# A change to a kernel

A Trainium2 kernel in Tile. Each change is traced through the code before it is run; then its result is given, and at the end why.

## The inputs

From the reference program:

~~~python
D_MODEL = 1024
BATCH = 1
SEQ = 512
DEPTH = 2
HEAD_DIM = 64
MIX_WIDTH = D_MODEL
A_HEADS = 4
DIFF_QK_DIM = HEAD_DIM // 2
DIFF_V_DIM = HEAD_DIM
B_HEADS = 6
C_HEADS = 6
DILATED_PATTERNS = ((128, 1), (512, 4), (2048, 16))
Q_BLOCK = 128
ROPE_THETA = 10000.0
D_FF = 2816
CONV_WIDTH = 3
NORM_EPS = 1e-6
SUBLN_EPS = 1e-5
FORGET_BIAS_INIT = 4.0
A_Q = A_HEADS * 2 * DIFF_QK_DIM
A_K = A_HEADS * 2 * DIFF_QK_DIM
A_V = A_HEADS * DIFF_V_DIM
B_W = B_HEADS * HEAD_DIM
C_W = C_HEADS * HEAD_DIM
IN_COLS = A_Q + A_K + A_V + 3 * B_W + 3 * C_W + C_HEADS
kernel_name = 'hybrid_diff_dilated_fox_block'
_drawn_inputs = setup_inputs
def setup_inputs(seed: int = 0) -> dict:
    key = jax.random.key(seed)
    ks = jax.random.split(key, 18)
    f32 = jnp.float32
    n = jax.random.normal
    return {
        'x': n(ks[0], (BATCH, SEQ, D_MODEL), f32),
        'c': n(ks[1], (BATCH, D_MODEL), f32),
        'w_mod': n(ks[2], (DEPTH, D_MODEL, 6 * D_MODEL), f32) * (0.5 * D_MODEL ** -0.5),
        'b_mod': n(ks[3], (DEPTH, 6 * D_MODEL), f32) * 0.02,
        'g_attn': 1.0 + 0.02 * n(ks[4], (DEPTH, D_MODEL), f32),
        'w_in': n(ks[5], (DEPTH, D_MODEL, IN_COLS), f32) * D_MODEL ** -0.5,
        'diff_lambda': n(ks[6], (DEPTH, 4, DIFF_QK_DIM), f32) * 0.1,
        'subln_g': 1.0 + 0.02 * n(ks[7], (DEPTH, DIFF_V_DIM), f32),
        'forget_bias': FORGET_BIAS_INIT + 0.5 * n(ks[8], (DEPTH, C_HEADS), f32),
        'w_out': n(ks[9], (DEPTH, MIX_WIDTH, D_MODEL), f32) * MIX_WIDTH ** -0.5,
        'g_mlp': 1.0 + 0.02 * n(ks[10], (DEPTH, D_MODEL), f32),
        'w_up': n(ks[11], (DEPTH, D_MODEL, 2 * D_FF), f32) * D_MODEL ** -0.5,
        'conv_w': n(ks[12], (DEPTH, CONV_WIDTH, D_FF), f32) * CONV_WIDTH ** -0.5,
        'conv_b': n(ks[13], (DEPTH, D_FF), f32) * 0.02,
        'w_down': n(ks[14], (DEPTH, D_FF, D_MODEL), f32) * D_FF ** -0.5,
        'g_final': 1.0 + 0.02 * n(ks[15], (D_MODEL,), f32),
    }
def setup_inputs(seed=0):
    import zlib
    import numpy as np
    out = dict(_drawn_inputs(seed))
    spreads = {}
    factors = {'g_attn': 8.0,
     'diff_lambda': 8.0,
     'subln_g': 8.0,
     'forget_bias': 3.026,
     'g_mlp': 6.97,
     'conv_b': 8.0,
     'g_final': 2.853}
    for name, (base, spread) in spreads.items():
        noise = np.random.default_rng([zlib.crc32(name.encode()), seed]).standard_normal(out[name].shape)
        drawn = base * np.exp(spread * noise) if base else spread * noise
        out[name] = jnp.asarray(drawn.astype(out[name].dtype))
    for name, factor in factors.items():
        out[name] = (out[name] * factor).astype(out[name].dtype)
    return out
~~~

## The kernel

This version passes the check below. Parts that the changes do not touch are left out, as marked.

~~~python
import math
from contextlib import ExitStack
import concourse.bass as bass
import concourse.tile as tile
from concourse import mybir
from concourse._compat import with_exitstack
F32 = mybir.dt.float32
F32R = mybir.dt.float32r
AF = mybir.ActivationFunctionType
ALU = mybir.AluOpType
AX = mybir.AxisListType
SEQ = 512
DM = 1024
DEPTH = 2
DFF = 2816
KC = DM // 128
FC = DFF // 128
NCONST = 1408
VZ = 262
ORDER = [(k, "AABBBCCC".index(k) + int(n)) for k, n in "B0 B1 A0 C0 A1 C1 B2 C2".split()]
QKB = 14
C_CM, C_BM, C_ID, C_TRI, C_BLK = 0, 512, 1024, 1152, 1280
# ... lines 23 to 48 left out
):
    nc = tc.nc
    PS = bass.MemoryType.PSUM
    V, A, T, G = nc.vector, nc.scalar, nc.tensor, nc.gpsimd
    const = ctx.enter_context(tc.tile_pool(name="const", bufs=1))
    xp = ctx.enter_context(tc.tile_pool(name="xp", bufs=1))
    hs = ctx.enter_context(tc.tile_pool(name="hs", bufs=28))
    rawp = ctx.enter_context(tc.tile_pool(name="rawp", bufs=3))
    wp = ctx.enter_context(tc.tile_pool(name="wp", bufs=2))
    mrp = ctx.enter_context(tc.tile_pool(name="mrp", bufs=2))
    tp = ctx.enter_context(tc.tile_pool(name="tp", bufs=4))
    sp = ctx.enter_context(tc.tile_pool(name="sp", bufs=1))
    sm = ctx.enter_context(tc.tile_pool(name="sm", bufs=8))
    mm = ctx.enter_context(tc.tile_pool(name="mm", bufs=3, space=PS))
    ps_s = ctx.enter_context(tc.tile_pool(name="ps_s", bufs=2, space=PS))
    ps_t = ctx.enter_context(tc.tile_pool(name="ps_t", bufs=2, space=PS))
    ps_o = ctx.enter_context(tc.tile_pool(name="ps_o", bufs=1, space=PS))
    def tmp(name, tag):
        if tag == "rp":
            return rpp[0].tile([128, SEQ], F32, tag=tag, name=name, bufs=4)
        return tp.tile([128, SEQ], F32, tag=tag, name=name, bufs=4)
    rpp = [None]
    ropep = [None]
    aux = []
    def tick():
        for g in list(aux):
            if next(g, StopIteration) is StopIteration:
                aux.remove(g)
    def drain(gens):
        while any(g in aux for g in gens):
            tick()
    cst = const.tile([128, NCONST], F32, name="cst")
    ident = cst[:, C_ID:C_ID + 128]
    tri = cst[:, C_TRI:C_TRI + 128]
    ones = const.tile([128, 128], F32, name="ones")
    blk = cst[:, C_BLK:C_BLK + 128]
    scb = const.tile([128, 1024], F32, name="scb")
    eps = const.tile([128, 2], F32, name="eps")
    x = xp.tile([128, KC, SEQ], F32, name="x")
    gA = const.tile([128, DEPTH, KC], F32, name="gA")
    gM = const.tile([128, DEPTH, KC], F32, name="gM")
    gF = const.tile([128, KC], F32, name="gF")
    bm = const.tile([128, DEPTH, 48], F32, name="bm")
    cw = const.tile([128, DEPTH, 3, FC], F32, name="cw")
    cb = const.tile([128, DEPTH, FC], F32, name="cb")
    sg = const.tile([128, DEPTH], F32, name="sg")
    fb = const.tile([128, DEPTH, 6], F32, name="fb")
    lpt = []
    modc = const.tile([128, DEPTH, 48], F32, name="modc")
    scl = const.tile([128, DEPTH, 2, KC], F32, name="scl")
    nlam = const.tile([128, DEPTH], F32, name="nlam")
    plan = []
    for l in range(DEPTH):
        def qkv(idx, at="wp"):
            p = ORDER[idx][1]
            return [(wqk[l, 2 * p], 1024, at), (wqk[l, 2 * p + 1], 1024, at)]
        plan += qkv(0, "pt") + [(wvz[l, 0], 4 * VZ, "wp"), (wvz[l, 1], 4 * VZ, "wp")]
        for idx in range(8):
            if idx < 7:
                plan += qkv(idx + 1)
            if idx < 6:
                plan += [(wv[l, idx // 2, idx % 2], 1024, "wp")]
        nout = 5
        for m in range(nout):
            plan += [(wout[l, m], 896, "wp")]
        plan += [(woutl[l], 1024, "pt")]
        for m in range(nout, 8):
            plan += [(wout[l, m], 896, "wp" if m < 7 else "pt")]
        for c in range(FC):
            if c in SCH:
                plan += [((wup[l, 2 * c + 1], wup[l, 2 * c]), f, "st") for f in range(7)]
            else:
                plan += [(wup[l, j], 1024, "wx" if j == 2 else "wp") for j in (2 * c, 2 * c + 1)]
        for m in range(KC):
            for b in range(0, FC, 8):
                n = min(8, FC - b)
                plan += [(wdown[l, m, :, 128 * b:128 * (b + n)], 128 * n, "wp" if m < 7 else "hs" if n == 8 else "wx")]
    class Weights:
        def __init__(self):
            self.raw, self.w = {}, {}
            self.nd = self.nh = self.nl = self.nu = 0
            self.pt = None
            self.loads, self.live, self.sums, self.tags, self.wx = [], set(), {}, {}, None
            for i, (src, n, at) in enumerate(plan):
                if at != "st":
                    self.loads.append((i, src, n))
                elif n == 0:
                    self.loads += [(i, s, 1024) for s in src]
        def dma(self, upto):
            while self.nd < len(self.loads) and self.loads[self.nd][0] < upto:
                i, src, n = self.loads[self.nd]
                old = self.nd - 3
                if old in self.live and "st" in (plan[i][2], plan[self.loads[old][0]][2]):
                    return
                t = rawp.tile([128, 4 * VZ], F32, tag="raw", name="raww")
                nc.sync.dma_start(out=t[:, 0:n], in_=src)
                self.raw.setdefault(i, []).append((self.nd, t))
                self.live.add(self.nd)
                self.nd += 1
        def form(self, i):
            f = plan[i][1]
            if f == 0:
                self.dma(i + 1)
            (nu, up), (ng, gate) = self.raw[i - f]
            a11, a12, a21, a22 = gate[:, 0:512], gate[:, 512:1024], up[:, 0:512], up[:, 512:1024]
            s = self.sums
            def add(name, a, b):
                s[name] = tmp(name, "ev")
                V.tensor_tensor(out=s[name], in0=a, in1=b, op=ALU.add)
            if f == 1:
                add("s3", a11, a21)
            elif f == 2:
                add("s1", a21, a22)
                add("s2", s["s1"], a11)
            elif f == 6:
                add("s4", a12, s["s2"])
            src = (lambda: a11, lambda: s["s3"], lambda: s["s2"], lambda: a22, lambda: s["s1"], lambda: a12,
                   lambda: s["s4"])[f]()
            tag = min(("wx", "whi", "wlo"), key=self.held().count)
            if tag == "wx":
                t = self.wx.tile([128, 1024], F32R, tag="wx", name="wst", bufs=2)
            else:
                t = wp.tile([128, 4 * VZ], F32R, tag=tag, name="wst")
            self.tags[i] = (tag,)
            A.activation(out=t[:, 0:512], in_=src, func=AF.Copy)
            V.tensor_tensor(out=t[:, 512:1024], in0=src, in1=t[:, 0:512].bitcast(F32), op=ALU.subtract)
# ... lines 175 to 180 left out
        def hi(self, upto):
            while self.nh < min(upto, len(plan)):
# ... lines 183 to 188 left out
                self.dma(i + 1)
                if at == "pt" and self.pt is None:
                    return
                res = []
# ... lines 193 to 197 left out
                else:
                    if at == "wp":
                        h = wp.tile([128, 4 * VZ], F32R, tag="whi", name="whi")
                        lo = wp.tile([128, 4 * VZ], F32R, tag="wlo", name="wlo")
                    elif at == "wx":
                        h, lo = (self.wx.tile([128, 1024], F32R, tag="wx", name="wxd", bufs=2) for _ in range(2))
                    else:
                        t = self.pt.tile([128, 2, 1024], F32R, tag="vv", name="wv", bufs=2)
# ... lines 206 to 215 left out
                if self.nh <= i:
                    return
                if plan[i][2] == "st":
                    self.nl += 1
                    continue
                n, raw = self.raw.pop(i)[0]
                self.live.discard(n)
                for c, m, h, lo in self.w[i]:
                    V.tensor_tensor(out=lo[:, 0:m], in0=raw[:, c:c + m], in1=h[:, 0:m].bitcast(F32), op=ALU.subtract)
                self.nl += 1
        def use(self):
            i = self.nu
            self.lo(i + 1)
            self.nu += 1
            res = self.w.pop(i)
            if plan[i][2] == "st":
                return res
            def cols(c0, c1):
                for c, m, h, lo in res:
                    if c <= c0 < c + m:
                        return h[:, c0 - c:c1 - c], lo[:, c0 - c:c1 - c]
            return cols
        def held(self):
            res = []
            for i in range(self.nu - 2, self.nh):
                if i == self.nu - 2 and plan[i][2] != "st":
                    continue
                res += self.tags.get(i, {"wp": ("whi", "wlo"), "wx": ("wx", "wx")}.get(plan[i][2], ()))
            return res
        def step(self):
            i = self.nh
            if i >= len(plan) or self.nl < i:
                return False
            held = self.held()
            if plan[i][2] == "st":
                return min(held.count(t) for t in ("wx", "whi", "wlo")) < 2
            return plan[i][2] == "wp" and held.count("whi") < 2 and held.count("wlo") < 2
        def pump(self, q):
            if any(p[2] == "st" for p in plan[self.nu - 2:self.nu + 3]):
                if q == 0:
                    self.dma(self.nu + 9)
                elif q in (1, 2) and self.step():
                    self.lo(self.nh + 1)
                return
            if q == 0:
                self.dma(self.nu + 2)
            elif q == 1:
                self.hi(self.nu + 1)
            elif q == 2:
                self.lo(self.nu + 1)
    W = Weights()
    def mod_load(l, ci, q=nc.sync):
        raw = mrp.tile([128, 1024], F32, tag="raw", name="rawm")
        q.dma_start(out=raw, in_=wmod[l, ci])
        return raw
    def mod_gen2(units):
        raws = [mod_load(*u, G) for u in units[:2]]
        for _ in range(4):
            yield
        for n, (l, u) in enumerate(units):
            g = mod_stream(l, u, raws[n])
            for i in range(MODY):
                with tc.high_priority(offset=-200), tc.issue_after(anchor[0]):
                    next(g, None)
                    if i == 2 and n + 2 < len(units):
                        raws.append(mod_load(*units[n + 2], G))
                yield
    def mod_stream(l, ci, raw=None):
        part, m = divmod(ci, 8)
        if raw is None:
            raw = mod_load(l, ci)
            yield
        dst = modc[:, l, ci:ci + 1]
        V.tensor_tensor_reduce(out=raw, in0=raw, in1=scb, scale=1.0, scalar=bm[:, l, ci:ci + 1],
                               op0=ALU.mult, op1=ALU.add, accum_out=dst)
        yield
        yield
        yield
        if m < 7:
            return
        c = slice(8 * part, 8 * part + 8)
        if part in (1, 4):
            g = gA if part == 1 else gM
            V.scalar_tensor_tensor(out=scl[:, l, part // 4, :], in0=modc[:, l, c], scalar=1.0,
                                   in1=g[:, l, :], op0=ALU.add, op1=ALU.mult)
    def mod_gen(units, off):
        for l, u in units:
            g = mod_stream(l, u)
            while True:
                with tc.high_priority(offset=-off), (tc.issue_after(anchor[0]) if anchor[0] else ExitStack()):
                    if next(g, StopIteration) is StopIteration:
                        break
                yield
    def split_gen(src, hi, lo):
        A.activation(out=hi, in_=src, func=AF.Copy)
        yield
        V.tensor_tensor(out=lo, in0=src, in1=hi.bitcast(F32), op=ALU.subtract)
        yield
    def pair_tiles(pool, tag, name):
        hi = pool.tile([128, SEQ], F32R, tag=tag, name=name + "h")
        lo = pool.tile([128, SEQ], F32R, tag=tag, name=name + "l")
        return hi, lo
    def mm3(ps, w, rhs, first, last, c=slice(0, SEQ), lo_last=False):
        T.matmul(ps[:, c], w[0], rhs[0][:, c], start=first, stop=False, skip_group_check=True)
        if lo_last:
            T.matmul(ps[:, c], w[1], rhs[0][:, c], start=False, stop=False, skip_group_check=True)
            T.matmul(ps[:, c], w[0], rhs[1][:, c], start=False, stop=last, skip_group_check=True)
            return
        T.matmul(ps[:, c], w[0], rhs[1][:, c], start=False, stop=False, skip_group_check=True)
        T.matmul(ps[:, c], w[1], rhs[0][:, c], start=False, stop=last, skip_group_check=True)
    def feat_q(ps, w, act, first=True, last=True, k0=0):
        n = len(act)
        for k in range(n):
            mm3(ps, w(128 * (k0 + k), 128 * (k0 + k) + 128), act[k], first and k == 0, last and k == n - 1)
            W.pump(k)
            yield
    ss = {}
    anchor = [None, None]
    gate = [None]
    last_silu = [None]
    H0, H1 = slice(0, 64), slice(64, 128)
    HALVES = (slice(0, SEQ // 2), slice(SEQ // 2, SEQ))
    ALL = slice(0, SEQ)
    def sq_add(k, c=ALL):
        if k == 0:
            ss["acc"] = tmp("sqacc", "e")
            A.activation(out=ss["acc"], in_=x[:, k, :], func=AF.Square)
        else:
            sq = tmp("sq", "ev")
            A.activation(out=sq[:, c], in_=x[:, k, c], func=AF.Square)
            V.tensor_tensor(out=ss["acc"][:, c], in0=ss["acc"][:, c], in1=sq[:, c], op=ALU.add)
    def rstd_part(r, c=ALL, ps=None, load=True):
        if ps is None:
            ps = ps_t.tile([128, SEQ], F32, tag="pt", name="ssps")
            T.matmul(ps[:, c], ones, ss["acc"][:, c], start=True, stop=True)
        if c.start == 0 and load:
            with tc.issue_after(last_silu[0]):
                ss["pre"] = A.preload_act_table_set("natural_log_exp_and_others").ins
        with tc.issue_after(ss["pre"]):
            A.activation(out=r[:, c], in_=ps[:, c], func=AF.Ln, bias=eps[:, 0:1], scale=1.0 / DM)
        A.activation(out=r[:, c], in_=r[:, c], func=AF.Exp, scale=-0.5)
    def h_part(h, l, which, k, r, c=ALL, ps=False):
        if len(h) == k:
            h.append(pair_tiles(hs, "hs", "h"))
        hi, lo = h[k]
        t = (mm, ps_t)[k % 2].tile([128, SEQ], F32, tag=("mm", "pt")[k % 2], name="ht") if ps else tmp("ht", "e")
        sh = modc[:, l, 24 * which + k:24 * which + k + 1]
        V.scalar_tensor_tensor(out=t[:, c], in0=x[:, k, c], scalar=scl[:, l, which, k:k + 1], in1=r[:, c],
                               op0=ALU.mult, op1=ALU.mult)
        anchor[1] = A.activation(out=hi[:, c], in_=t[:, c], func=AF.Identity, bias=sh, scale=1.0).ins
        anchor[0] = V.scalar_tensor_tensor(out=lo[:, c], in0=t[:, c], scalar=sh, in1=hi[:, c].bitcast(F32),
                                           op0=ALU.add, op1=ALU.subtract).ins
    def norm_start(l, which, n):
        h, r = [], tmp("rstd", "e")
        rstd_part(r, HALVES[0], load=(which == 0))
        for k in range(n):
            h_part(h, l, which, k, r, HALVES[0])
        return h, r
    def gated_add(l, part, m, ps, c=ALL):
        g = modc[:, l, 8 * part + m:8 * part + m + 1]
        ins = V.scalar_tensor_tensor(out=x[:, m, c], in0=ps[:, c], scalar=g, in1=x[:, m, c], op0=ALU.mult, op1=ALU.add).ins
        sq_add(m, c)
        gate[0] = ins
    class Init:
        pass
    def load_rope(kind):
        t = ropep[0].tile([128, 2, SEQ], F32, tag="rope", name="rope")
        nc.sync.dma_start(out=t, in_=rope["AB".index(kind)].rearrange("c p t -> p c t"))
        return t
    def attn_init(l, unit=None, ps0=None, nst=None):
        st = Init()
        h, r = nst or ([], ps_o.tile([128, SEQ], F32, tag="o", name="rstd"))
        st.h = h
        n0 = len(h)
        st.qps = [ps_s.tile([128, SEQ], F32, tag="s", name="qkps") for _ in range(2)]
        ws = []
        def q_part(k, c):
            first, last = k == 0, k == KC - 1
            for j in range(2):
                mm3(st.qps[j], ws[j](128 * k, 128 * k + 128), h[k], first, last, c, unit is None and c is HALVES[1])
        for half, c in enumerate(HALVES if unit is None else (ALL,)):
            if half or nst is None:
                rstd_part(r, c, ps0)
            for k in range(KC):
# ... lines 400 to 405 left out
                q_part(k, c)
                if half == 1 and k in (1, 3, 5):
                    W.pump(k // 2)
        return st
    def prep():
        lp = lpt[0]
        for l in range(DEPTH):
            lam_init = 0.8 - 0.6 * math.exp(-0.3 * l)
            V.tensor_scalar(out=sg[:, l:l + 1], in0=sg[:, l:l + 1], scalar1=1.0 - lam_init, scalar2=None, op0=ALU.mult)
            pr = sm.tile([128, 2, 32], F32, tag="lam", name="pr", bufs=1)
            V.tensor_tensor(out=pr, in0=lp[:, l, 0::2, :], in1=lp[:, l, 1::2, :], op=ALU.mult)
            sd = sm.tile([128, 2], F32, tag="lam2", name="sd", bufs=1)
# ... lines 418 to 422 left out
    def layer_attn(l, ap, mods, st, rt0):
# ... lines 424 to 428 left out
        def v_post(q, cols):
            vv = vvs[q]
            for t in range(2):
                src = [cols(2 * t + b).rearrange("p (h d) -> p h d", h=4) for b in range(2)]
                for b in range(2):
                    A.activation(out=vv[:, 2 * t + b, :, 0:64], in_=src[b], func=AF.Copy)
                yield
                for b in range(2):
                    V.tensor_tensor(out=vv[:, 2 * t + b, :, 64:128], in0=src[b],
                                    in1=vv[:, 2 * t + b, :, 0:64].bitcast(F32), op=ALU.subtract)
                yield
        vps = {}
        z = sm.tile([128, 4, 6], F32, tag="z0", name="z", bufs=1)
        def v_half(q, half):
            nb, n = (1, VZ) if q == 0 else (2, 256)
            if half == 0:
                pools = {"m": (mm, "mm"), "t": (ps_t, "pt"), "o": (ps_o, "o")}
                vps[q] = [pools[c][0].tile([128, SEQ], F32, tag=pools[c][1], name="vps")
# ... lines 447 to 449 left out
            for j in range(4):
                k = 4 * half + j
                wc = w(n * j, n * j + n)
                for tb in range(4):
                    b = slice(128 * tb, 128 * tb + 128)
                    d = pss[tb // nb][:, 256 * (tb % nb):256 * (tb % nb) + n]
                    go = k == 0 and tb % nb == 0
                    en = k == KC - 1
                    T.matmul(d, h[k][0][:, b], wc[0], start=go, stop=False, skip_group_check=True)
# ... lines 459 to 462 left out
            if half == 1:
# ... lines 464 to 466 left out
                vvs[q] = ap.tile([128, 4, 4, 128], F32R, tag="vv", name="vv", bufs=2)
                aux.append(v_post(q, lambda tb: pss[tb // nb][:, 256 * (tb % nb):256 * (tb % nb) + 256]))
        def stack_gen(src, side, res, pair=None):
            R = (H0, H1)
            def sub(out, h):
                V.tensor_tensor(out=out, in0=src[R[h]], in1=res[h][R[h]].bitcast(F32), op=ALU.subtract)
            for h in range(2):
# ... lines 474 to 483 left out
                if dup is not None:
                    A.activation(out=dup, in_=src[R[h]], func=AF.Copy)
                if side == 1 and pair is None:
                    A.activation(out=res[2 + h][R[1 - h]], in_=res[2 + h][R[h]].bitcast(F32), func=AF.Copy)
                yield
# ... lines 489 to 495 left out
        def qk_post(idx, side, ps, kind):
            n = 2 + 2 * side if kind == "B" else 4
            res = [ap.tile([128, SEQ], F32R, tag="qk", name="qk", bufs=QKB) for _ in range(n)]
# ... lines 499 to 530 left out
        def rope_tile(kind):
            if kind not in rt:
                rt.clear()
                rt[kind] = load_rope(kind)
            return rt[kind]
        qkdone = set()
        def done(idx):
            return (idx, 0) in qkdone and (idx, 1) in qkdone
        def qk_chunk(idx, side):
            ps = mm.tile([128, SEQ], F32, tag="mm", name="qkps")
            yield from feat_q(ps, W.use(), h)
            g = qk_post(idx, side, ps, ORDER[idx][0])
            next(g)
            aux.append(g)
        def after(g):
            while True:
                with tc.issue_after(anchor[0]), tc.issue_after(anchor[1]):
                    if next(g, StopIteration) is StopIteration:
                        return
                yield
        def fz_post():
            def small(tag, shape=(128, 4, 6), dt=F32):
                return sm.tile(list(shape), dt, tag=tag, name=tag, bufs=1)
# ... lines 554 to 575 left out
            pf = ps_t.tile([128, SEQ], F32, tag="pt", name="pf")
# ... lines 577 to 599 left out
            pa = ps_t.tile([128, SEQ], F32, tag="pt", name="pa")
            for tb in range(4):
                T.transpose(pa[0:48, 128 * tb:128 * tb + 128], au[:, tb].rearrange("p s h c -> p (s h c)"), ident)
            aT = ap.tile([48, SEQ], F32R, tag="aug", name="aT", bufs=1)
# ... lines 604 to 608 left out
        def out_part(m):
            ops[m] = mm.tile([128, SEQ], F32, tag="mm", name="ops") if m < 3 else ps_s.tile([128, SEQ], F32, tag="s", name="ops")
            w = W.use()
            for k in range(7):
                while o[k] is None:
                    tick()
                mm3(ops[m], w(128 * k, 128 * k + 128), o[k], k == 0, False)
                W.pump(k)
                yield
# ... lines 618 to 628 left out
        def fill(idx, share):
            f = fills[idx]
            f[2] += share * f[1]
            n = 0
            while f[0] and f[2] > 0.3:
                if next(f[0][0], StopIteration) is StopIteration:
                    f[0].pop(0)
# ... lines 636 to 647 left out
        def emit_S(b):
# ... lines 649 to 652 left out
            if kind != "A":
                s = ps_s.tile([128, SEQ], F32, tag="s", name="s")
# ... lines 655 to 662 left out
            for mp in range(2):
                s = ps_s.tile([128, SEQ], F32, tag="s", name="s")
# ... lines 665 to 667 left out
        def emit_max(b):
# ... lines 669 to 673 left out
            for s in S.pop(b):
                e = tmp("e", "e")
                nm = sm.tile([128, 1], F32, tag="nm", name="nm")
# ... lines 677 to 680 left out
        def emit_exp(b):
            idx, kind, hh, i = blocks[b]
            n = 128 * (i + 1)
            if hh == 0 and i == 0:
                dens[idx] = sm.tile([128, 4, 2], F32, tag="dens", name="dens", bufs=3)
            res = []
            for mp, (e, nm) in enumerate(E[b]):
                den = sm.tile([128, 1], F32, tag="den", name="den") if mp else dens[idx][:, i, hh:hh + 1]
                anchor[1] = A.activation(out=e[:, 0:n], in_=e[:, 0:n], func=AF.Exp, bias=nm, scale=-1.0, accum_out=den).ins
                res.append((e, den))
            E[b] = res
        dens = {}
        def emit_norm(b):
            idx, kind, hh, i = blocks[b]
            n = 128 * (i + 1)
            e0, den0 = E[b][0]
            if kind == "A":
                e1, den1 = E[b][1]
                rd = sm.tile([128, 1], F32, tag="rd", name="rd")
                V.reciprocal(out=rd, in_=den1)
                V.scalar_tensor_tensor(out=rd, in0=rd, scalar=nlam[:, l:l + 1], in1=den0, op0=ALU.mult, op1=ALU.mult)
                V.scalar_tensor_tensor(out=e0[:, 0:n], in0=e1[:, 0:n], scalar=rd, in1=e0[:, 0:n],
                                       op0=ALU.mult, op1=ALU.add)
            E[b] = e0
        def emit_T(b):
# ... lines 706 to 709 left out
            else:
                pt = ps_t.tile([128, SEQ], F32, tag="pt", name="pt")
# ... lines 712 to 714 left out
            if i % 2 == 0:
                n = (384, 1024)[i // 2]
                pts["cur"] = tuple(ap.tile([128, n], F32R, tag="%s%d" % (t, i), name=t, bufs=1) for t in ("pth", "ptl"))
            pts[b] = (pt,) + pts["cur"]
        def pt_views(b):
            i = blocks[b][3]
            pt, pth, ptl = pts[b]
            if i < 2:
                return pt[:, 0:384], pth, ptl
            n = i + 1
            c = slice(128 * (i % 2), 128 * (i % 2) + 128)
            v = [t.rearrange("p (j q) -> p j q", q=256)[:, 0:n, c] for t in (pth, ptl)]
            return pt[:, 0:128 * n].rearrange("p (j q) -> p j q", q=128), v[0], v[1]
        def emit_hi(b):
            if blocks[b][3]:
                p3, dh, dl = pt_views(b)
                A.activation(out=dh, in_=p3, func=AF.Copy)
        def emit_lo(b):
            if blocks[b][3]:
                p3, dh, dl = pt_views(b)
                V.tensor_tensor(out=dl, in0=p3, in1=dh.bitcast(F32), op=ALU.subtract)
        def emit_PV(b):
# ... lines 737 to 742 left out
            if half == 0:
                po_t["cur"] = ps_o.tile([128, SEQ], F32, tag="o", name="po")
# ... lines 745 to 757 left out
            if half == 1:
                aux.append(head_post(idx, kind, hh, po))
        def head_post(idx, kind, hh, po):
            yield
# ... lines 762 to 778 left out
            pr = ps_t.tile([128, SEQ], F32, tag="pt", name="pr")
# ... lines 780 to 784 left out
            if kind == "A":
# ... lines 786 to 788 left out
                ps = ps_t.tile([128, SEQ], F32, tag="pt", name="sbps")
# ... lines 790 to 801 left out
        for side in range(2):
            g = qk_post(0, side, st.qps[side], ORDER[0][0])
            next(g)
            aux.append(g)
        modg = mod_gen(mods, 0)
        if l == 0:
# ... lines 808 to 815 left out
        def running(name):
            return any(g.__name__ == name for g in aux)
        def ready(b):
            idx, kind, hh, i = blocks[b]
            if hh or i:
                return
            while (idx, 1) not in qks:
                fill(idx - 1, 0.1)
            while not done(idx):
                tick()
# ... lines 826 to 828 left out
        for b in range(nb + lag):
            idx = blocks[min(b, nb - 1)][0]
            while idx and fills[idx - 1][0]:
                fill(idx - 1, 1.0)
            p = b - lag
            if l == 0 and b == 6:
                lpt.append(mrp.tile([128, 1024], F32, tag="raw", name="lp")[:, 0:256].rearrange(
                    "p (l j d) -> p l j d", l=DEPTH, j=4))
                nc.sync.dma_start(out=lpt[0], in_=lamp)
            if l == 0 and b == 10:
                with tc.issue_after(anchor[0]), tc.issue_after(anchor[1]):
                    prep()
            if b == 3:
                aux.append(after(fz_post()))
            if p >= 0:
                emit_T(p)
# ... lines 845 to 863 left out
            if b >= ms:
                for _ in range(int((b - ms + 1) * mr) - int((b - ms) * mr)):
                    next(modg, None)
        aux.append(modg)
        for idx in range(8):
            while fills[idx][0]:
                fill(idx, 1.0)
        while any(g.__name__ == "head_post" for g in aux):
            tick()
        wl = W.use()
        def finish(m, c=ALL):
            mm3(ops[m], wl(128 * m, 128 * m + 128), o[7], False, True, c)
            gated_add(l, 2, m, ops[m], c)
# ... lines 877 to 885 left out
        for half, c in enumerate(HALVES):
            for j, m in enumerate((6, 7)):
                if half == 0:
                    ops[m] = mm.tile([128, SEQ], F32, tag="mm", name="ops")
# ... lines 890 to 895 left out
            if half == 0:
                while any(g.__name__.startswith("mod_gen") for g in aux):
                    tick()
                nst = norm_start(l, 1, 5)
        W.pump(2)
        W.pt = None
        return nst
    def layer_mlp(l, mp, nst):
        h, r = nst
        n0 = len(h)
        ms = []
        def post(c, pg, pu_box):
            y = tmp("y", "e")
            A.activation(out=y, in_=pg, func=AF.Identity, bias=cb[:, l, c:c + 1], scale=cw[:, l, 2, c:c + 1])
            yield
            V.scalar_tensor_tensor(out=y[:, 1:SEQ], in0=pg[:, 0:SEQ - 1], scalar=cw[:, l, 1, c:c + 1], in1=y[:, 1:SEQ],
                                   op0=ALU.mult, op1=ALU.add)
            yield
            V.scalar_tensor_tensor(out=y[:, 2:SEQ], in0=pg[:, 0:SEQ - 2], scalar=cw[:, l, 0, c:c + 1], in1=y[:, 2:SEQ],
                                   op0=ALU.mult, op1=ALU.add)
            yield
            yield
            yield
            last_silu[0] = A.activation(out=y, in_=y, func=AF.Silu).ins
            yield
            while not pu_box:
                yield
            anchor[0] = V.tensor_tensor(out=y, in0=y, in1=pu_box[0], op=ALU.mult).ins
            yield
            res = pair_tiles(hs, "hs", "m") if c < 6 or c == FC - 1 else pair_tiles(mp, "m", "m")
            yield from split_gen(y, *res)
            ms[c] = res
        pg = mm.tile([128, SEQ], F32, tag="mm", name="pg")
        pu = mm.tile([128, SEQ], F32, tag="mm", name="pu")
        wg, wu = W.use(), W.use()
        for half, c in enumerate(HALVES):
            if half:
                rstd_part(r, c, load=False)
            for k in range(KC):
                if half or k >= n0:
                    h_part(h, l, 1, k, r, c)
                mm3(pg, wg(128 * k, 128 * k + 128), h[k], k == 0, k == KC - 1, c, half == 1)
                tick()
            for k in range(KC):
                mm3(pu, wu(128 * k, 128 * k + 128), h[k], k == 0, k == KC - 1, c)
                if half:
                    W.pump(k)
        LO, HI = HALVES
        tf = []
        def tforms():
            for kp in range(KC // 2):
                a, b = h[kp], h[kp + KC // 2]
                f = []
                for hi, lo in (a, b):
                    f.append(tmp("hf", "ev"))
                    V.tensor_tensor(out=f[-1], in0=hi.bitcast(F32), in1=lo.bitcast(F32), op=ALU.add)
                    yield
                    yield
                    yield
                td, te = tmp("td", "ev"), tmp("te", "ev")
                for out, p, q, op in ((td[:, LO], f[0][:, LO], f[0][:, HI], ALU.subtract),
                                      (td[:, HI], f[0][:, HI], f[1][:, HI], ALU.subtract),
                                      (te[:, LO], td[:, HI], f[0][:, LO], ALU.subtract),
                                      (te[:, HI], f[1][:, LO], te[:, LO], ALU.add)):
                    V.tensor_tensor(out=out, in0=p, in1=q, op=op)
                    yield
                res = []
                for t in (td, te):
                    hi, lo = pair_tiles(mp, "m", "t")
                    yield from split_gen(t, hi, lo)
                    yield
                    res += [(hi[:, LO], lo[:, LO]), (hi[:, HI], lo[:, HI])]
                tf.append(res)
        def seven(c):
            pg = mm.tile([128, SEQ], F32, tag="mm", name="pg")
            pu = ps_s.tile([128, SEQ], F32, tag="s", name="pu")
            def prod(d, rhs, start=False):
                w = W.use()
                for k in range(KC // 2):
                    hi, lo = w[:, 128 * k:128 * k + 128], w[:, 512 + 128 * k:640 + 128 * k]
                    rh, rl = rhs(k)
                    T.matmul(d, hi, rh, start=start and k == 0, stop=False, skip_group_check=True)
                    T.matmul(d, hi, rl, start=False, stop=False, skip_group_check=True)
                    T.matmul(d, lo, rh, start=False, stop=k == KC // 2 - 1, skip_group_check=True)
                    W.pump(k)
                    if k % 2:
                        tick()
            def plain(half, cc):
                return lambda k: tuple(t[:, cc] for t in h[k + half * KC // 2])
            def tform(j):
                return lambda k: tf[k][j]
            k1, k2 = tmp("k1", "e"), tmp("k2", "e")
            prod(pg[:, HI], plain(0, LO), True)
            with tc.high_priority(offset=150):
                A.activation(out=k1[:, LO], in_=pg[:, HI], func=AF.Copy)
            prod(pu[:, LO], tform(1), True)
            with tc.high_priority(offset=150):
                A.activation(out=k1[:, HI], in_=pu[:, LO], func=AF.Copy)
            prod(pg[:, HI], tform(2))
            with tc.high_priority(offset=150):
                A.activation(out=k2[:, LO], in_=pg[:, HI], func=AF.Copy)
            prod(pu[:, LO], tform(3))
            with tc.high_priority(offset=150):
                V.tensor_tensor(out=pu[:, LO], in0=pu[:, LO], in1=k2[:, LO], op=ALU.subtract)
            prod(pg[:, HI], tform(0))
            with tc.high_priority(offset=150):
                V.tensor_tensor(out=pu[:, HI], in0=k1[:, HI], in1=pg[:, HI], op=ALU.subtract)
            prod(pg[:, LO], plain(1, LO))
            V.tensor_tensor(out=pg[:, LO], in0=pg[:, LO], in1=k1[:, LO], op=ALU.add)
            prod(pg[:, HI], plain(1, HI))
            g = post(c, pg, [pu])
            next(g)
            aux.append(g)
        for c in range(FC):
            ms.append(None)
            box = []
            if l == 0 and c == max(SCH):
                aux.append(mod_gen2([(0, u) for u in range(40, 48)] + [(1, u) for u in range(48)]))
            if c in SCH:
                while any(g.__name__ == "tforms" for g in aux):
                    tick()
                seven(c)
                continue
            if c == 0:
                g = post(c, pg, box)
                next(g)
                aux.append(g)
                box.append(pu)
                aux.append(tforms())
                continue
            pg = mm.tile([128, SEQ], F32, tag="mm", name="pg")
            for _ in feat_q(pg, W.use(), h):
                tick()
            g = post(c, pg, box)
            next(g)
            aux.append(g)
            pu = mm.tile([128, SEQ], F32, tag="mm", name="pu")
            for _ in feat_q(pu, W.use(), h):
                tick()
            box.append(pu)
        for m in range(KC - 1):
            ps = mm.tile([128, SEQ], F32, tag="mm", name="dps")
            for b in range(0, FC, 8):
                n = min(8, FC - b)
                w = W.use()
                if b + n == FC:
                    while any(g.__name__ == "post" for g in aux):
                        tick()
                for _ in feat_q(ps, w, ms[b:b + n], first=(b == 0), last=(b + n == FC)):
                    tick()
            gated_add(l, 5, m, ps)
        ps = mm.tile([128, SEQ], F32, tag="mm", name="dps")
        ws = [W.use() for _ in range(3)]
        for half, c in enumerate(HALVES):
            for k in range(FC):
                j = k % 8
                mm3(ps, ws[k // 8](128 * j, 128 * j + 128), ms[k], k == 0, k == FC - 1, c)
                if half == 0 and k in (8, 12, 16):
                    W.pump((8, 12, 16).index(k))
                tick()
            gated_add(l, 5, KC - 1, ps, c)
            if half == 0:
                while any(g.__name__.startswith("mod_gen") for g in aux):
                    tick()
                if l + 1 < DEPTH:
                    nst = norm_start(l + 1, 0, 2)
            if l + 1 == DEPTH:
                final(c)
        return nst
    def final(c):
        if c.start == 0:
            ss["rf"] = tmp("rstd", "e")
        r = ss["rf"]
        rstd_part(r, c)
        for k in range(KC):
            A.activation(out=x[:, k, c], in_=x[:, k, c], func=AF.Copy, scale=gF[:, k:k + 1])
        for k in range(0, KC, 2):
            xk = x[:, k:k + 2, c]
            V.tensor_tensor(out=xk, in0=xk, in1=r[:, c].unsqueeze(1).to_broadcast([128, 2, SEQ // 2]), op=ALU.mult)
            (nc.sync, A)[k // 2 % 2].dma_start(out=out[:, k:k + 2, c], in_=xk)
    with ExitStack():
        V.memset(ones, 1.0)
        V.memset(eps[:, 0:1], 1e-6)
        V.memset(eps[:, 1:2], 1e-5)
        for t, a in ((bm, bmod), (gA, gattn)):
            G.dma_start(out=t, in_=a)
        ropes = ExitStack()
        ropep[0] = ropes.enter_context(tc.tile_pool(name="rope0", bufs=1))
        with tc.tile_pool(name="start", bufs=1) as stp:
# ... lines 1085 to 1089 left out
            for q in range(2):
                cps = mm.tile([128, SEQ], F32, tag="mm", name="cps")
# ... lines 1092 to 1097 left out
            def mu_load(u):
                mus[u] = stp.tile([128, 2, 1024], F32, tag="mu", name="mu", bufs=6)
                for j in (1, 0):
                    src = wmod[0, 8 * j + u]
                    last_load[0] = nc.sync.dma_start(out=mus[u][:, j, :], in_=src).ins
# ... lines 1103 to 1106 left out
                    W.dma(W.nd + 1)
                else:
                    k = int(op[1])
                    nc.sync.dma_start(out=x[:, k:k + 2, :], in_=xT[:, k:k + 2, :])
            ps0 = ps_t.tile([128, SEQ], F32, tag="pt", name="ssps")
            for k in range(KC):
                sq = tmp("sq", "ev")
                A.activation(out=sq, in_=x[:, k, :], func=AF.Square)
                if k % 2 == 0:
                    sq0 = sq
                    continue
                V.tensor_tensor(out=sq, in0=sq, in1=sq0, op=ALU.add)
                T.matmul(ps0, ones, sq, start=(k == 1), stop=(k == KC - 1))
            W.lo(2)
            def unit(m):
                for j in (1, 0):
                    ci = 8 * j + m
                    mu, dst, bias = mus[m][:, j, :], modc[:, 0, ci:ci + 1], bm[:, 0, ci:ci + 1]
                    if (m, j) in POOL_COLS:
                        G.tensor_tensor(out=mu, in0=mu, in1=scb, op=ALU.mult)
                        A.activation(out=mu, in_=mu, func=AF.Copy, accum_out=dst)
                        V.tensor_scalar(out=dst, in0=dst, scalar1=bias, scalar2=None, op0=ALU.add)
                    else:
                        mp = sm.tile([128, 1], F32, tag="mp", name="mp")
                        for q in range(2):
                            mq = mu[:, 512 * q:512 * q + 512]
                            V.tensor_tensor_reduce(out=mq, in0=mq, in1=scp[q], scale=1.0, scalar=mp if q else bias,
                                                   op0=ALU.mult, op1=ALU.add, accum_out=dst if q else mp)
                    if j == 1:
                        V.tensor_scalar(out=scl[:, 0, 0, m:m + 1], in0=modc[:, 0, ci:ci + 1], scalar1=1.0,
                                        scalar2=gA[:, 0, m:m + 1], op0=ALU.add, op1=ALU.mult)
            rt0 = load_rope(ORDER[0][0])
            st = attn_init(0, unit, ps0)
            W.pt = None
            with tc.issue_after(last_load[0]):
                for t, a in ((fb, fbias), (cst, consts), (sg, sublng), (gM, gmlp), (gF, gfin), (cw, convw),
                             (cb, convb)):
                    nc.sync.dma_start(out=t, in_=a)
        for l in range(DEPTH):
            if l:
                ropep[0] = ropes.enter_context(tc.tile_pool(name="rope%d" % l, bufs=1))
            with ropes, tc.tile_pool(name="attn%d" % l, bufs=8) as ap:
                rpp[0] = ap
                W.pt = ap
                if l:
                    st = attn_init(l, nst=nst)
                    rt0 = load_rope(ORDER[0][0])
                nst = layer_attn(l, ap, [(0, u) for u in range(16, 40)] if l == 0 else [], st, rt0)
            with tc.tile_pool(name="mlp%d" % l, bufs=30) as mp:
                while any(g.__name__.startswith("mod_gen") for g in aux):
                    tick()
                anchor[0] = gate[0]
                W.wx = mp
                nst = layer_mlp(l, mp, nst)
                while aux:
                    tick()
SCH = (5, 6, 8, 9, 11, 12, 13)
MODY = 6
STARTUP = "m0 x0 x2 x4 x6 w w m1 m2 m3 m4 m5 m6 m7 w w".split()
POOL_COLS = [(int(u[0]), int(u[1])) for u in "10 20 30 40 50 60 70 61".split()]
def _constants(np):
    P = np.arange(128)
    d = P[:, None] - (np.arange(512)[None, :] - 384)
    cm = np.where(d >= 0, 0.0, -1e30)
    mult = ((d >= 0) & (d <= 128)).astype(np.int64) + ((d >= 0) & (d % 4 == 0)) + ((d >= 0) & (d % 16 == 0))
    bmk = np.where(mult > 0, 8.0 * np.log(np.maximum(mult, 1)), -1e30)
    ident = np.eye(128)
    tri = (P[:, None] <= P[None, :]).astype(np.float64)
    blk = (P[:, None] // 64 == P[None, :] // 64).astype(np.float64)
    consts = np.concatenate([cm, bmk, ident, tri, blk], axis=1).astype(np.float32)
    rope = np.zeros((2, 2, 128, SEQ), np.float32)
    for w, dim in ((0, 32), (1, 64)):
        ex = np.arange(0, dim, 2, dtype=np.float32) / np.float32(dim)
        inv = np.float32(1.0) / (np.float32(10000.0) ** ex).astype(np.float32)
        ang = np.arange(SEQ, dtype=np.float32)[:, None] * inv[None, :].astype(np.float32)
        cos, sin = np.cos(ang).astype(np.float32), np.sin(ang).astype(np.float32)
        for p in range(128):
            r = (p % dim) // 2
            rope[w, 0, p] = cos[:, r]
            rope[w, 1, p] = -sin[:, r] if p % 2 == 0 else sin[:, r]
    return consts, rope
def _layout(np, inp):
    f = {k: np.asarray(v) for k, v in inp.items()}
    L = DEPTH
    def col(a, n):
        return np.ascontiguousarray(a.reshape(a.shape[:-1] + (n, 128)).swapaxes(-1, -2))
    def kp(w):
        return w.reshape(w.shape[0], w.shape[1] // 128, 128, w.shape[2]).transpose(0, 2, 1, 3)
    a = {}
    a["xT"] = np.ascontiguousarray(f["x"][0].T.reshape(KC, 128, SEQ).transpose(1, 0, 2))
    a["cT"] = np.ascontiguousarray(f["c"])
    a["wmod"] = np.ascontiguousarray(f["w_mod"].transpose(0, 2, 1)).reshape(L, 48, 128, DM)
    a["bmod"] = np.ascontiguousarray(f["b_mod"].reshape(L, 48, 128).transpose(2, 0, 1))
    a["gattn"] = np.ascontiguousarray(f["g_attn"].reshape(L, KC, 128).transpose(2, 0, 1))
    a["gmlp"] = np.ascontiguousarray(f["g_mlp"].reshape(L, KC, 128).transpose(2, 0, 1))
    a["gfin"] = col(f["g_final"], KC)
    w = f["w_in"]
    vbase = {"A": 512, "B": 1536 - 256, "C": 2688 - 640}
    v = np.concatenate([w[:, :, vbase[kd] + 128 * p:vbase[kd] + 128 * p + 128] for kd, p in ORDER], axis=2)
    v = v.reshape(L, 2, 4, 128, 4, 256)
    v = v.transpose(0, 4, 1, 3, 2, 5)
    a["wv"] = np.ascontiguousarray(v[:, 1:]).reshape(L, 3, 2, 128, 1024)
    fz = w[:, :, 3072:3078].reshape(L, 2, 4, 128, 6).transpose(0, 1, 3, 2, 4)
    a["wvz"] = np.concatenate([v[:, 0], fz], axis=4).reshape(L, 2, 128, 4 * VZ)
    chunks = []
    for base_q, base_k, n, hd in ((0, 256, 2, 32), (768, 1152, 3, 64), (1920, 2304, 3, 0)):
        cols = np.arange(128)
        if hd:
            cols = cols.reshape(128 // hd, 2, hd // 2).transpose(0, 2, 1).reshape(-1)
        for p in range(n):
            for b in (base_q, base_k):
                chunks.append(kp(w[:, :, b + 128 * p + cols]))
    a["wqk"] = np.ascontiguousarray(np.stack(chunks, axis=1)).reshape(L, 16, 128, 1024)
    a["lamp"] = np.ascontiguousarray(np.broadcast_to(f["diff_lambda"], (128,) + f["diff_lambda"].shape))
    a["sublng"] = np.ascontiguousarray(np.concatenate([f["subln_g"], f["subln_g"]], axis=1).T)
    a["fbias"] = np.ascontiguousarray(np.broadcast_to(f["forget_bias"], (128,) + f["forget_bias"].shape))
    def outch(wt):
        k = kp(wt)
        n = wt.shape[2] // 128
        k = k.reshape(L, 128, k.shape[2], n, 128).transpose(0, 3, 1, 2, 4)
        return np.ascontiguousarray(k).reshape(L, n, 128, -1)
# ... lines 1228 to 1238 left out
def kernel(**inputs):
# ... lines 1240 to 1246 left out
    for name, a in _layout(_np, inputs).items():
        arrays[f"in_{name}_dram"] = a
        args.append(nc.dram_tensor(f"in_{name}_dram", a.shape, _mybir.dt.from_np(a.dtype), kind="ExternalInput").ap())
    args.append(nc.dram_tensor("out_0_dram", (128, KC, SEQ), _mybir.dt.float32, kind="ExternalOutput").ap())
# ... lines 1251 to 1256 left out
~~~

## The check

Each version is built for the chip and then run in the instruction-level simulator with its race detector on. The run must end, and the outputs must be finite and agree with the reference within bounds. A version can fail by a data race, a semaphore race, a deadlock, NaN or inf, wrong values, a read of memory that it has not written, or a refusal by the build. The simulator fills memory that was never written with NaN and refuses most reads of bytes that still belong to an earlier tile. Tile gives a tile its slot at its first write; tiles of one tag take their slots in the order in which the code first writes them, while other ready work may be reordered; a deadlock over slots is found when the kernel is built. The race detector takes semaphore waits and drains, with what follows from them, as order. Queue order serves between TensorE's matmuls and transposes, except in the row-tile case below; on another engine it does not order a compute instruction's write after an earlier compute instruction's read, whatever the distance. It also counts as data races, when nothing orders them, two engines on one PSUM bank and 32-partition quadrant, reads included; two matmuls from different row tiles of one tiling mode into one bank and quadrant; and two Pool instructions in which different Q7 cores both read or both write the same 16 partitions, the cores being counted from each operand's start partition. A wait on an engine's compute instruction covers its earlier compute instructions. Most reads of SBUF or PSUM bytes last written under another tensor's name are refused, padding included.

## Change 1, to the kernel above

~~~diff
--- before.py
+++ after.py
@@ -951,7 +951,6 @@
                     V.tensor_tensor(out=f[-1], in0=hi.bitcast(F32), in1=lo.bitcast(F32), op=ALU.add)
                     yield
                     yield
-                    yield
                 td, te = tmp("td", "ev"), tmp("te", "ev")
                 for out, p, q, op in ((td[:, LO], f[0][:, LO], f[0][:, HI], ALU.subtract),
                                       (td[:, HI], f[0][:, HI], f[1][:, HI], ALU.subtract),
@@ -963,7 +962,6 @@
                 for t in (td, te):
                     hi, lo = pair_tiles(mp, "m", "t")
                     yield from split_gen(t, hi, lo)
-                    yield
                     res += [(hi[:, LO], lo[:, LO]), (hi[:, HI], lo[:, HI])]
                 tf.append(res)
         def seven(c):
@@ -1160,7 +1158,7 @@
                 nst = layer_mlp(l, mp, nst)
                 while aux:
                     tick()
-SCH = (5, 6, 8, 9, 11, 12, 13)
+SCH = (4, 5, 6, 8, 9, 10, 12, 13)
 MODY = 6
 STARTUP = "m0 x0 x2 x4 x6 w w m1 m2 m3 m4 m5 m6 m7 w w".split()
 POOL_COLS = [(int(u[0]), int(u[1])) for u in "10 20 30 40 50 60 70 61".split()]
~~~

### Trace

1. The hunks, in order.
 - Hunk 1 drops one of three `yield`s after each `hf` write in `tforms` (tag "ev" of pool `tp`, 4 slots).
 - Hunk 2 drops the `yield` after each `split_gen` in `tforms` (tags "ev" and "m").
 - Hunk 3 changes `SCH` from seven chunks starting at 5 to eight starting at 4. It alters `plan`, the tags "wx"/"whi"/"wlo"/"raw", the "pu" bank choice, and when `form` first writes its "ev" sums.

2. Length of `tforms`. Before: each `kp` yields 2×3 + 4 + 2×3 = 16, so 64 in all. After: 2×2 + 4 + 2×2 = 12, so 48. It is appended at c = 0, before `continue`. Each plain chunk then ticks 16 times (two `feat_q` of 8). Before, chunks 1 to 4 gave 64 ticks; now chunks 1 to 3 give 48. The totals match, and `while any(g.__name__ == "tforms" ...)` catches a remainder. Completion before `seven` therefore holds in program order.

3. Is the tag "ev" shared during those ticks? `hf`, `hf`, `td`, `te` take four slots per `kp`, and `form` calls `tmp(name, "ev")` for s3, s1, s2, s4. Slots go in order of first write, so the interleaving has to be counted.

4. When `form` first runs. Let chunk c have plan indices b+2c and b+2c+1; the first "st" entry is now b+8.
 - In chunk 2's second half `nu` = b+6, and `plan[nu-2:nu+3]` reaches b+8, so `pump` takes the "st" branch. Earlier pumping by `hi(nu + 1)` at nu = b+5 left nh = b+6. At q = 1 it forms b+6; at q = 2 `held` has whi twice, so `step` is False.
 - Chunk 3, first half, nu = b+7: q = 1 forms b+7, q = 2 forms f = 0 in "wx" (no sum).
 - Chunk 3, second half, nu = b+8: `held` gives wx 1, whi 1, wlo 1. At q = 1 it forms f = 1 (writes s3); then wx is 2 and whi 1, so q = 2 forms f = 2 (writes s1, then s2).
 Lines 183–188 and 175–180 are left out; the printed `step` and `pump` fix these positions.

5. Where `tforms` stands. `feat_q` pumps before it yields, so in chunk 3's second half pump 1 follows tick 41 and pump 2 follows tick 42. For `kp` = 3 the yields are 37 to 48: first `hf` at 37, second at 39, `td[:, LO]` at 41, `td[:, HI]` at 42, `te[:, LO]` at 43, `te[:, HI]` at 44, splits at 45 to 48. First writes on "ev" are thus: f0, f1, td, s3, s1, s2, te.

6. Do four slots serve that order? f0, f1, td and s3 fill them. s3 is last read in its own `form`, so s1 can take its slot. Now s2 needs one:
 - f0 is still read by `te[:, LO]`, whose line is `(te[:, LO], td[:, HI], f[0][:, LO], ALU.subtract)`;
 - f1 is still read by `te[:, HI]`;
 - td is read by `te[:, LO]` and by its split;
 - s1 is read by s2's own add, `add("s2", s["s1"], a11)`, and again at f = 4.
 The first three wait for writes of te. But te is first written after s2 in code order, so it takes a slot only after s2. s2 waits for te and te for s2. Reordering of other ready work does not help, since first writes of one tag keep their order.

7. The passing code against this count. There "st" started at chunk 5, so s3 followed tick 57 and s1/s2 followed tick 58, with `te[:, LO]` at 57 and `te[:, HI]` at 58. te already had its slot, f0 was free for s3, and f1 and then s3's slot were free for s1 and s2. The count agrees with its passing, with no tick to spare. The removed yields moved the four subtract/add steps from 7 and 6 ticks before the end to 5 and 4, while `form` stayed at 7 and 6.

8. Other places. The "m" tag holds 16 t tiles plus pairs for c = 6 to 20; the last scheduled chunk is still 13, so m tiles before it number 14, total 30 of 30, as before. The gaps at 7 and 11 are single plain chunks, a shape the old 7 and 10 had. `mod_gen2` still starts at `max(SCH)` = 13. No new operand kinds appear; the arithmetic of `seven` is the same for chunks 4 and 10.

9. Forecast: the cycle in step 6 is met in layer 0, on every schedule, when slots are assigned. The build should report a deadlock over tag "ev" before any value is computed; nothing else found comes earlier.

Verdict before the run: it deadlocks (chance of passing: 5 in 100).

### Result

The version deadlocked.

~~~text
DeadlockException: Deadlock detected!
Tile rawm_5115 (needed by I-5116, InstDMACopy from kernel.py::269) is waiting for a slot of tag 'raw' of pool 'mrp' (bufs=2); all of that tag's slots are held by rawm_5049, rawm_5051.
Tile s2_3899 (needed by I-3900, InstTensorTensor from kernel.py::157) is waiting for a slot of tag 'ev' of pool 'tp' (bufs=4); all of that tag's slots are held by hf_3859, hf_3867, s1_3897, td_3880.
Tile raww_4031 (needed by I-4032, InstDMACopy from kernel.py::144) is waiting for a slot of tag 'raw' of pool 'rawp' (bufs=3); all of that tag's slots are held by raww_3825, raww_3878, raww_3961.
If the tiles on a line above must be live at the same time, raise bufs= for their tag or give some of them another tag.
  line 1249, in kernel: with _tile.TileContext(nc) as tc:
~~~

## Trying a fix

Steps 5 and 6 found it: `s2_3899` waits on 'ev' of `tp` (bufs=4), held by `hf_3859`, `hf_3867`, `td_3880` and `s1_3897`. A repair must first-write the last `te` before `s2`; shortening `tforms` keeps the new `SCH` and costs no SBUF.

~~~diff
--- before.py
+++ after.py
@@ -950,5 +950,4 @@
                     f.append(tmp("hf", "ev"))
                     V.tensor_tensor(out=f[-1], in0=hi.bitcast(F32), in1=lo.bitcast(F32), op=ALU.add)
-                    yield
                     yield
                 td, te = tmp("td", "ev"), tmp("te", "ev")
~~~

Each `kp` now yields 2 + 4 + 4 = 10 times, 40 in all. The last `te` is first written at tick 35, its last split at tick 40, and `s3` only after tick 41, so no `form` sum comes between. Slot counts do not change. The remaining risk is a second fault around the new runs 4 to 6 and 8 to 10, in the weight or raw slots, that this deadlock hid; the printed guards suggest none. Chance of passing: 86 in 100.

The patched version passed the check.

The pass confirms that 40 `yield` steps put every `te` ahead of the sums, and that the runs 4 to 6 and 8 to 10 hid no second fault; the patched version was not run on a chip. The patch cures the fault. It keeps `SCH` and gives up one more pause after each `hf` write. "must first-write the last `te` before `s2`" is too weak: written between s1 and s2, `te` would find no free slot. On one tag of four slots it has to precede s1.

## Why change 1 failed

The stated rule decides: tiles of one tag are first written in code order, so a tile waits for ever when every slot of its tag still has a reader that needs that tile itself or one first written after it. Here `te` was needed for the slots of f0, f1 and td, and s2 itself for the slot of s1. Before the change, `SCH` started at 5 and the longer `tforms` still wrote both `te` halves before s1 and s2, which protected these lines. The message names no layer, so layer 0 is only the likely place. The waits on 'rawp' and 'mrp' are likely consequences, since both went with this patch.

On a chip. The build stops while the instructions are being ordered, so no program exists and nothing reaches a chip.

The trace in hindsight. The forecast was right, and by the true cause; steps 4 to 6 decided it. Step 7 has two false claims. One is "with no tick to spare": at one tick later `te[:, LO]` would come at 58, still before s1 and s2, and `te[:, HI]`, ready work, could free f1; two ticks later breaks it. The other is that "the four subtract/add steps" moved from 7 and 6 ticks before the end to 5 and 4: those are the two `te` steps alone, and the four moved from 9, 8, 7 and 6 to 7, 6, 5 and 4. The other counts hold: 64 and 48 yields, 57 and 58, 30 tiles of "m". Step 4 rested on the left-out body of `hi`; the four holders in the message bear out its place for s1 and s2. Step 8 named no second fault, and the patched version, with the same `SCH`, showed none.

To carry over. When a change moves the start of a phase or drops yields from a generator that shares a tag with it, list the first writes of that tag tick by tick, and check that for each new tile at least one slot of the tag is free, or comes free without needing that tile or one first written later.
